# A change to a kernel

A Trainium2 kernel in Tile for eight cores. Each change is traced through the code before it is run; then its result is given, and at the end why.

## The inputs

From the reference program:

~~~python
D_MODEL = 1024
BATCH = 1
SEQ = 512
DEPTH = 2
GRID_W = 64
CTX_LEN = 256
N_MIXERS = 3
FFN_HIDDEN = -(-8 * D_MODEL // (3 * 256)) * 256
CONV_WIDTH = 3
MLA_HEADS = D_MODEL // 64
MLA_Q_LORA = 3 * D_MODEL // 4
MLA_KV_LORA = D_MODEL // 4
MLA_NOPE = 64
MLA_ROPE = 32
MLA_V = 64
DIFF_HEADS = 8
DIFF_HEAD_DIM = D_MODEL // (2 * DIFF_HEADS)
ROPE_THETA = 10000.0
NORM_EPS = 1e-6
Q_BLOCK = 128
kernel_name = 'hybrid_conv_mla_diffattn_dit_trunk'
~~~

## The kernel

This version passes the check below. Parts that the changes do not touch are left out, as marked.

~~~python
import ml_dtypes
import numpy as np
from concourse import bass, mybir
import concourse.tile as tile
BF = mybir.dt.bfloat16
F16 = mybir.dt.float16
F32 = mybir.dt.float32
I32 = mybir.dt.int32
ALU = mybir.AluOpType
ACT = mybir.ActivationFunctionType
AX = mybir.AxisListType
G = [list(range(8))]
N_CORES = 8
D = 1024
FS = 352
EPS = 1e-6
SC = 2.0 ** -6
MS = 64.0
MT = [(0, 128), (128, 128), (256, 96)]
def input_shard_spec():
    eight = ("core_a", "core_b", "hbm")
    return {
        "ffn_w_gate": (None, None, eight),
        "ffn_w_up": (None, None, eight),
        "ffn_w_down": (None, eight, None),
        "mla_w_q_up": (None, None, eight),
        "mla_w_kv_up": (None, None, eight),
    }
def _rope_np():
    inv = 10000.0 ** (-np.arange(0, 16, 2, dtype=np.float32) / 16)
    row = np.repeat(np.arange(8, dtype=np.float32), 64)
    col = np.tile(np.arange(64, dtype=np.float32), 8)
    ar, ac = row[:, None] * inv, col[:, None] * inv
    ang = np.concatenate([ar, ar, ac, ac], -1)
    return np.cos(ang).T.copy(), np.sin(ang).T.copy()
def _rot_np():
    m = np.zeros((32, 32), np.float32)
    for a in (0, 16):
        for i in range(8):
            m[a + 8 + i, a + i] = -1.0
            m[a + i, a + 8 + i] = 1.0
    return m
def kernel(tc, ins, outs):
    nc = tc.nc
    out = outs[0]
    V, S, P, PE = nc.vector, nc.scalar, nc.gpsimd, nc.tensor
    cos, sin = _rope_np()
    kcs = np.zeros((8, 2, 32, 64), np.float32)
    for r in range(8):
        for p in range(2):
            t = 256 * p + 32 * r
            kcs[r, p, :, 0:32] = cos[:, t:t + 32]
            kcs[r, p, :, 32:64] = sin[:, t:t + 32]
    qcs_d = nc.inline_tensor(np.ascontiguousarray(np.concatenate([cos, sin], 1)), name="qcs")
    kcs_d = nc.inline_tensor(kcs, name="kcs")
    cst = np.zeros((128, 480), np.float32)
    cst[:, 0:128] = np.eye(128)
    cst[0:64, 128:192] = 1.0 / 64
    cst[64:96, 192:224] = 1.0 / 32
    cst[0:64, 224:288] = 1.0 / 64
    cst[64:128, 288:352] = 1.0 / 64
    csh = np.zeros((128, 224), np.float16)
    csh[:, 0:128] = np.eye(128)
    csh[64:96, 128 + 64:128 + 96] = _rot_np()
    cst_np = np.concatenate([cst[:, 0:352].astype(ml_dtypes.bfloat16), csh.view(ml_dtypes.bfloat16)], 1)
    cst_d = nc.inline_tensor(np.ascontiguousarray(cst_np), name="cst")
    from contextlib import ExitStack
    ET = mybir.EngineType
    with ExitStack() as es:
        sb = es.enter_context(tc.sbuf_pool(name="sb", bufs=1))
        wk = es.enter_context(tc.sbuf_pool(name="wk", bufs=1))
        psA = es.enter_context(tc.psum_pool(name="psA", bufs=6))
        psB = es.enter_context(tc.psum_pool(name="psB", bufs=2))
        es.enter_context(tc.manual_schedule(engines={ET.PE, ET.Activation, ET.DVE, ET.SP, ET.Pool}))
        _n = [0]
        def T(shape, dt, name, tag=None, pool=sb):
            _n[0] += 1
            return pool.tile(list(shape), dt, name="%s_%d" % (name, _n[0]), tag=tag or "%s_%d" % (name, _n[0]))
        def W(shape, dt, name):
            return T(shape, dt, name, name, wk)
        def PA(shape, dt=F32):
            return T(shape, dt, "pa", "pa", psA)
        def PB(shape, dt=F32):
            return T(shape, dt, "pb", "pb", psB)
        big = []
        def load(dst, src, eng=None, deep=0):
            l = (eng or nc.sync).dma_start(out=dst, in_=src)
            if deep:
                if len(big) >= deep:
                    after(l, big[-deep])
                big.append(l)
            return l
        def after(load_inst, inst):
            tc.add_manual_dep(load_inst.ins, inst.ins.name, mybir.DependencyInfo(mybir.DependencyClass.Sync, mybir.DependencyReason.DATA), reason="order of loads")
        class Block:
            def __init__(self, name, bufs):
                self.t = {k: T(sh, dt, k, tag) for k, (sh, dt, tag) in bufs.items()}
                self.block = tc.collective(replica_groups=G, shared_outs=[t[:] for t in self.t.values()], sems=len(bufs), stream=name)
                self.cc = self.block.__enter__()
                self.sem = dict(zip(bufs, self.cc.sems))
            def send(self, k, src, repeat=None, rearrange=None):
                dst = self.t[k]
                inc = self.cc.remote_dma_broadcast_einops(dst[:], src, remote_sem=self.sem[k], repeat=repeat, rearrange=rearrange)
                self.cc.wait_inc(self.sem[k], inc, acquire=[dst[:]])
                return dst
            def close(self):
                self.block.__exit__(None, None, None)
        GATHER = dict(repeat="R p f -> S p R f")
        A2A = dict(rearrange="R p S f -> S p R f")
        kp_ = lambda ap: ap.rearrange("(k p) n -> p k n", p=128)
        col = lambda ap: ap.rearrange("(a b) -> a b", b=1)
# ... lines 112 to 114 left out
        cstb = T([128, 576], BF, "cstb")
# ... lines 116 to 122 left out
        modA = T([128, 8, 256], BF, "modA", "modA")
        load(modA[:], kp_(ins["mod_w"][0, :, bass.ds(pid * 256, 256)]))
        win = T([128, 8, 3, 128], BF, "win", "win")
        def load_x(p):
            s_ = ins["x"][0, 256 * p:256 * p + 256, :] if p < 2 else ins["ctx"][0, :, :]
            for h in range(2):
                load(xall[:, 2 * p + h, :], s_[128 * h:128 * h + 128, :])
        def load_win(j):
            load(win[:, :, j, :], kp_(ins["conv_w_in"][0, :, bass.ds(pid * 128 + 1024 * j, 128)]))
# ... lines 132 to 154 left out
        def load_ffn(l):
            wg = T([128, 8, FS], BF, "wg", "wg")
            wu = T([128, 8, FS], BF, "wu", "wu")
            wd = T([128, 3, 1024], BF, "wd", "wd")
            for w_, n_ in ((wg, "ffn_w_gate"), (wu, "ffn_w_up")):
                for h in range(2):
                    load(w_[:, 4 * h:4 * h + 4, :], kp_(ins[n_][l, 512 * h:512 * h + 512, :]), deep=3)
            load(wd[:, 0, :], ins["ffn_w_down"][l, 0:128, :], deep=3)
            load(wd[:, 1, :], ins["ffn_w_down"][l, 128:256, :], deep=3)
            load(wd[0:96, 2, :], ins["ffn_w_down"][l, 256:352, :], deep=3)
            return wg, wu, wd
        ffnw = {0: load_ffn(0)}
        vrow1 = T([48, 128], BF, "vrow1")
        load(vrow1[:], rows(ins["mod_b"][1, :]))
        gq = T([96, 1], BF, "gq")
        gk = T([128, 1], BF, "gk")
        gkr = T([96, 1], BF, "gkr")
        load(gq[0:64, :], col(ins["mla_qn_nope_g"][0, :]))
        load(gq[64:96, :], col(ins["mla_qn_rope_g"][0, :]))
        load(gk[0:64, :], col(ins["mla_kn_nope_g"][0, :]))
        load(gk[64:128, :], col(ins["mla_kn_nope_g"][0, :]))
        load(gkr[64:96, :], col(ins["mla_kn_rope_g"][0, :]))
        qcs = T([96, 2, 512], F32, "qcs", "modA")
        kct = T([96, 2, 64], F32, "kct")
        wq = T([128, 6, 192], BF, "wq")
        wkn = T([128, 2, 128], BF, "wkn")
        wv = T([128, 2, 128], BF, "wv")
        def late_loads(first):
            mod1 = T([128, 8, 768], BF, "mod1", "mod1")
            for h in range(8):
                l = load(mod1[:, h, :], ins["mod_w"][1, 128 * h:128 * h + 128, bass.ds(pid * 768, 768)], deep=3)
                if h < 3:
                    after(l, first)
            mwi = T([128, 8, 1056], BF, "mwi", "mwi")
            for h in range(8):
                load(mwi[:, h, :], ins["mla_w_in"][0, 128 * h:128 * h + 128, :], deep=3)
            load(wq[:], kp_(ins["mla_w_q_up"][0, :, :]))
            for h in range(2):
                for w_, o in ((wkn, 0), (wv, 64)):
                    load(w_[:, :, 64 * h:64 * h + 64], kp_(ins["mla_w_kv_up"][0, :, 128 * h + o:128 * h + o + 64]))
            load(qcs[64:96, :, :], qcs_d[:, :].rearrange("p (a b) -> p a b", a=2))
            load(kct[64:96, :, :], kcs_d[bass.ds(pid, 1), :, :, :].rearrange("o a p n -> p (o a) n"))
            mwo = T([128, 8, 1024], BF, "mwo", "wout")
            for h in range(8):
                load(mwo[:, h, :], ins["mla_w_out"][0, 128 * h:128 * h + 128, :], deep=3)
            return mod1, mwi, mwo
        idb = cstb[:, 0:128]
        bdq = cstb[0:96, 128:224]
        bdk = cstb[:, 224:352]
        idh = cstb[:, 352:480].bitcast(F16)
        rotm = cstb[0:96, 480:576].bitcast(F16)
        def const(shape, val, name, dt=BF):
            t = T(shape, dt, name)
            P.memset(t[:], val)
            return t
        epst = const([128, 1], EPS, "epst", F32)
        c40 = const([128, 1], 40.0, "c40", F32)
        on1024 = const([128, 128], 1.0 / 1024, "on1024")
        zb = [const([128, 258], 0.0, "zb", F32) for _ in range(3)]
        on256 = const([128, 128], 1.0 / 256, "on256")
        on32 = const([96, 128], 1.0 / 32, "on32")
        epsQ = const([128, 32], EPS * 0.75 * 1024 / 128, "epsQ")
        epsKV = const([128, 32], EPS * 256 / 128, "epsKV")
        eps32 = const([96, 32], EPS, "eps32")
        qT = [T([97, 512], F16, "qT") for _ in range(2)]
        kT = [T([97, 768], F16, "kT") for _ in range(2)]
        Va = T([128, 6, 2, 128], F16, "Va")
        P.memset(Va[:, :, 0, 64:128], 1.0)
        P.memset(Va[:, :, 1, 0:64], 1.0)
        for h in range(2):
            P.memset(kT[h][96:97, :], MS)
        nmz = [[const([128, 97], 0.0, "nmz", F16) for _ in range(4)] for _ in range(2)]
        lts = [const([128, (288, 288, 96)[p]], 0.0, "lt", F16) for p in range(3)]
        def newton(x, shape, tag):
            K1 = -0.703952253
            y0 = W(shape, I32, tag + "i")
            V.tensor_scalar(y0[:], x.bitcast(I32), -0.5, float(0x5F1FFFF9), ALU.mult, ALU.add)
            y = y0[:].bitcast(F32)
            a = W(shape, F32, tag + "a")
            V.tensor_tensor(a[:], y, y, ALU.mult)
            V.tensor_tensor(a[:], a[:], x, ALU.mult)
            y1 = W(shape, F32, tag + "y")
            V.scalar_tensor_tensor(y1[:], a[:], 2.38924456, y, ALU.subtract, ALU.mult)
            b = W(shape, F32, tag + "b")
            V.tensor_tensor(b[:], y1[:], y1[:], ALU.mult)
            V.scalar_tensor_tensor(b[:], b[:], -0.5 * K1 ** 3, x, ALU.mult, ALU.mult)
            r = W(shape, F32, tag + "r")
            V.scalar_tensor_tensor(r[:], b[:], 1.5 * K1, y1[:], ALU.add, ALU.mult)
            return r[:]
        def lnexp_rsqrt(x, shape, tag, scale=1.0, bias=True):
            l = W(shape, F32, tag)
            S.activation(l[:], x, ACT.Ln, bias=epst[0:shape[0], 0:1] if bias else 0.0, scale=scale)
            S.activation(l[:], l[:], ACT.Exp, scale=-0.5)
            return l
        def table(silu):
            S.preload_act_table_set("silu_and_others" if silu else "natural_log_exp_and_others")
        def mm(out, lhsT, rhs, k, n):
            return PE.matmul(out, lhsT=lhsT, rhs=rhs, start=(k == 0), stop=(k == n - 1))
        table(True)
        pc = PB([128, 16], BF)
        PE.transpose(pc[:], crow[:], idb[0:16, 0:16])
        scT = T([128, 8, 2], F16, "scT")
        S.activation(scT[:].rearrange("p k s -> p s k"), pc[:].rearrange("p (s k) -> p s k", s=2), ACT.Silu)
        table(False)
        b8 = lambda w, dt=F16: [128, 8, w]
        B = Block("B", {
            "fA": (b8(4), F32, None), "fB": (b8(8), F32, None),
            "rb0": (b8(32), F16, None), "rb1": (b8(32), F16, None), "rb2": (b8(32), F16, None),
            "af0": (b8(256), F16, "af0"), "af1": (b8(256), F16, "af1"), "af2": (b8(256), F16, "af2")})
        def modvec(w, nch, name, blk, key):
            loc = T([128, nch * 2], F32, name + "l")
            ps = PB([128, nch * 2])
            for j in range(nch):
                for k in range(8):
                    mm(ps[:, 2 * j:2 * j + 2], w[:, k, 128 * j:128 * j + 128], scT[:, k, :], k, 8)
            S.copy(loc[:], ps[:])
            return blk.send(key, loc[:], **GATHER)
        def addbias(full, nvec, vcol0, name):
            o = T([128, nvec * 8, 2], F32, name)
            fv = full[:].rearrange("p r (c s) -> p (r c) s", s=2)
            for s_ in range(2):
                V.tensor_tensor(o[:, :, s_], fv[:, :, s_], vcol0, ALU.add)
            return o
        def gain(vec, gcol, name):
            o = T([128, 8, 2], F32, name)
            for s_ in range(2):
                V.scalar_tensor_tensor(o[:, :, s_], vec[:, :, s_], 1.0, gcol, ALU.add, ALU.mult)
            return o
        def bc(vec, p, n=32):
            return vec[:, :, p // 2:p // 2 + 1].to_broadcast([128, 8, n])
        fA = modvec(modA, 2, "mA", B, "fA")
# ... lines 286 to 301 left out
        def trans(p, b):
            pt = PA([128, 2, 256])
            for k2 in range(2):
                for q in range(2):
                    k = 2 * b + k2
                    PE.matmul(pt[:, k2, 128 * q:128 * q + 128], lhsT=xall[:, 2 * p + q, 128 * k:128 * k + 128], rhs=diag[:, 2 * p + q, :], start=True, stop=True)
            ptx[p, b] = pt
        def evac(p, b):
            s_ = p // 2
            for k2 in range(2):
                k = 2 * b + k2
                if b % 2 == 0:
                    S.activation(aT[p][:, k, :], ptx[p, b][:, k2, :], ACT.Identity, bias=sh0[:, k, s_:s_ + 1], scale=G0[:, k, s_:s_ + 1])
                else:
                    V.tensor_scalar(aT[p][:, k, :], ptx[p, b][:, k2, :], G0[:, k, s_:s_ + 1], sh0[:, k, s_:s_ + 1], ALU.mult, ALU.add)
        vT = T([128, 128], F32, "vT")
        pcon, rby = {}, []
        def w_in(p):
            pcon[p] = (PA([128, 2, 256]), PA([128, 256]))
            for j, o in ((1, pcon[p][0][:, 0, :]), (2, pcon[p][0][:, 1, :]), (0, pcon[p][1][:])):
                for k in range(8):
                    mm(o, win[:, k, j, :], aT[p][:, k, :], k, 8)
# ... lines 324 to 390 left out
        n = 32
        def resid(h, ps, gate, name, tag=None):
            t = W([128, 8, n], F32, "rs")
            V.tensor_tensor(t[:], ps[:], gate, ALU.mult)
            o = T([128, 8, n], F32, name, tag)
            V.tensor_tensor(o[:], t[:], h[:], ALU.add)
            return o
        class NormMod:
            def __init__(self, h, gE, p):
                self.p = p
                self.sq = W([128, 8, n], BF, "sq%d" % p)
                S.activation(self.sq[:], h[:], ACT.Square)
                self.hg = W([128, 8, n], F32, "hg%d" % p)
                V.tensor_tensor(self.hg[:], h[:], gE, ALU.mult)
            def mms(self):
                self.pm = PB([128, n])
                for k in range(8):
                    mm(self.pm[:], on1024[:], self.sq[:, k, :], k, 8)
            def out(self, sE, name, newt=False):
                if newt:
                    x = W([128, n], F32, "nnx")
                    V.tensor_scalar(x[:], self.pm[:], EPS, None, ALU.add)
                    r = newton(x[:], [128, n], "nn")
                else:
                    r = lnexp_rsqrt(self.pm[:], [128, n], "nnl")[:]
                V.tensor_tensor(self.hg[:], self.hg[:], r.unsqueeze(1).to_broadcast([128, 8, n]), ALU.mult)
                a = T([128, 8, n], F16, name, "%s_%d" % (name, self.p))
                V.tensor_tensor(a[:], self.hg[:], sE, ALU.add)
                return a
        def proj_local(w, rhs_k):
            ps = PA([128, 8, n])
            for m in range(8):
                for k in range(8):
                    mm(ps[:, m, :], w[:, k, 128 * m:128 * m + 128], rhs_k(k), k, 8)
            return ps
        class FFN:
            def __init__(self, l, p, a):
                self.l, self.p = l, p
                self.af = (D_ if l else B).send("af%d" % p, a[:].rearrange("p k n -> p (k n)"), **GATHER)
                self.afv = self.af[:].rearrange("p r (k n) -> p r k n", k=8)
                self.act = T([128, 3, 8 * n], F16, "act", "act%d" % p)
                if l == 0:
                    self.part = T([128, 8, 8, n], F16, "part", "part%d" % p)
                self.ps = {}
                self.first = None
            def proj(self, m, which):
                w = ffnw[self.l][which]
                m0, mw = MT[m]
                ps = PA([128, 8, n])
                for k in range(8):
                    i = mm(ps[0:mw], w[:, k, m0:m0 + mw], self.afv[:, :, k, :], k, 8)
                    self.first = self.first or i
                self.ps[which] = ps
            def gu_exp(self, m):
                mw = MT[m][1]
                e = W([128, 8, n], F32, "sg%d" % (m % 2))
                S.activation(e[0:mw], self.ps[0][0:mw], ACT.Relu, bias=c40[0:mw, 0:1])
                S.activation(e[0:mw], e[0:mw], ACT.Exp, bias=c40[0:mw, 0:1], scale=-1.0)
                S.activation(e[0:mw], e[0:mw], ACT.Ln, bias=1.0)
                S.activation(e[0:mw], e[0:mw], ACT.Exp, scale=-1.0)
                f = lambda t: t[0:mw].rearrange("p r n -> p (r n)")
                V.scalar_tensor_tensor(f(e), f(self.ps[0]), -40.0, f(e), ALU.max, ALU.mult)
                V.scalar_tensor_tensor(self.act[0:mw, m, :], f(self.ps[1]), SC, f(e), ALU.mult, ALU.mult)
            def gu(self, m):
                mw = MT[m][1]
                sg = W([128, 8, n], F32, "sg%d" % (m % 2))
                S.activation(sg[0:mw], self.ps[0][0:mw], ACT.Silu)
                f = lambda t: t[0:mw].rearrange("p r n -> p (r n)")
                V.scalar_tensor_tensor(self.act[0:mw, m, :], f(self.ps[1]), SC, f(sg), ALU.mult, ALU.mult)
            def gateup(self, m, exp=False):
                self.proj(m, 0)
                self.proj(m, 1)
                if exp:
                    self.gu_exp(m)
                else:
                    self.gu(m)
            def down1(self, m, eng):
                wd = ffnw[self.l][2]
                pd = PA([128, 8, n])
                for k, (k0, kw) in enumerate(MT):
                    mm(pd[:].rearrange("p s n -> p (s n)"), wd[0:kw, k, 128 * m:128 * m + 128], self.act[0:kw, k, :], k, 3)
                if eng is S:
                    S.copy(self.part[:, :, m, :], pd[:])
                else:
                    V.tensor_copy(self.part[:, :, m, :], pd[:])
# ... lines 476 to 488 left out
            def send(self):
                self.rp = C_.send("rp%d" % self.p, self.part[:].rearrange("p s m n -> p s (m n)"), **A2A)
            def reduce(self):
                pr = PA([128, 8, n])
                for r in range(8):
                    mm(pr[:].rearrange("p k n -> p (k n)"), idh, self.rp[:, r, :], r, 8)
                return pr
# ... lines 496 to 502 left out
        ps0 = proj_local(cwo, lambda k: rby[0][:, k, :])
        h1[0] = resid(h0[0], ps0, bc(g1, 0), "h1", "h10")
        nr0 = NormMod(h1[0], bc(G0f, 0), 0)
        w_in(2)
        nr0.mms()
        a = nr0.out(bc(S0, 0), "a0")
        f[0] = FFN(0, 0, a)
        ps1 = proj_local(cwo, lambda k: rby[1][:, k, :])
        conv(2)
        h1[1] = resid(h0[1], ps1, bc(g1, 1), "h1", "h11")
        nr1 = NormMod(h1[1], bc(G0f, 1), 1)
        nr1.mms()
        a = nr1.out(bc(S0, 1), "a0")
        f[1] = FFN(0, 1, a)
        table(True)
        f[0].gateup(0)
        ps2 = proj_local(cwo, lambda k: rby[2][:, k, :])
        f[0].gateup(1)
        h1[2] = resid(h0[2], ps2, bc(g1, 2), "h1", "h12")
        nr2 = NormMod(h1[2], bc(G0f, 2), 2)
        f[0].gateup(2)
        nr2.mms()
        a = nr2.out(bc(S0, 2), "a0", newt=True)
        f[2] = FFN(0, 2, a)
        B.close()
        mod1, mwi, mwo = late_loads(f[0].first)
        C_ = Block("C", {
            "rp0": (b8(256), F16, "rp0"), "fM": (b8(12), F32, None), "rl0": (b8(288), F16, "modB"),
            "rp1": (b8(256), F16, "rp1"), "rl1": (b8(288), F16, "win"),
            "rp2": (b8(256), F16, "rp2"), "rl2": (b8(96), F16, None)})
        for b in range(4):
            f[0].down(b, (S, V)[b % 2])
        f[0].send()
        V.tensor_scalar(g2[:], mB[:, 24:32, :], 1.0 / SC, None, ALU.mult)
        v1 = PB([128, 48], BF)
        PE.transpose(v1[:], vrow1[:], idb[0:48, 0:48])
        vT1 = T([128, 48], F32, "vT1")
        S.copy(vT1[:], v1[:])
        gq32 = T([96, 1], F32, "gq32")
        gk32 = T([128, 1], F32, "gk32")
        gkr32 = T([96, 1], F32, "gkr32")
        S.copy(gq32[:], gq[:])
        S.copy(gk32[:], gk[:])
        S.copy(gkr32[64:96], gkr[64:96])
        gL = T([128, 256], F32, "gL")
        S.activation(gL[:, 0:192].rearrange("p (m n) -> p m n", m=6), vT[:, V_QN:V_QN + 6].unsqueeze(2).to_broadcast([128, 6, 32]), ACT.Copy, scale=0.75 ** 0.5)
        S.activation(gL[:, 192:256].rearrange("p (m n) -> p m n", m=2), vT[:, V_KVN:V_KVN + 2].unsqueeze(2).to_broadcast([128, 2, 32]), ACT.Copy)
        rL = []
        class Latents:
            def __init__(self, p, a1):
                self.p = p
                self.q = 192 if p < 2 else 0
                q = self.q
                self.pl = PA([128, q + 64])
                self.pk = PB([96, 32])
                for m in range(2):
                    for k in range(8):
                        mm(self.pl[:, q + 32 * m:q + 32 * m + 32], mwi[:, k, 768 + 128 * m:896 + 128 * m], a1[:, k, :], k, 8)
                for k in range(8):
                    mm(self.pk[64:96, :], mwi[:, k, 1024:1056], a1[:, k, :], k, 8)
                for m in range(q // 32):
                    for k in range(8):
                        mm(self.pl[:, 32 * m:32 * m + 32], mwi[:, k, 128 * m:128 * m + 128], a1[:, k, :], k, 8)
            def post(self):
                q = self.q
                self.sk = W([96, 32], BF, "sqK")
                S.activation(self.sk[64:96], self.pk[64:96], ACT.Square)
                self.sq = W([128, 256], BF, "sqL")
                S.activation(self.sq[:, 0:q + 64], self.pl[:], ACT.Square)
                self.lg = W([128, 256], F32, "lg")
                V.tensor_tensor(self.lg[:, 0:q + 64], self.pl[:], gL[:, 192 - q:256], ALU.mult)
            def norms(self, newt=False):
                q, sq, sk = self.q, self.sq, self.sk
                pm = PA([128, 96])
                PE.matmul(pm[:, 0:32], lhsT=on32[64:96, :], rhs=sk[64:96, :], start=True, stop=False)
                PE.matmul(pm[:, 0:32], lhsT=on32[64:96, :], rhs=eps32[64:96, :], start=False, stop=True)
                for m in range(2):
                    PE.matmul(pm[:, 32:64], lhsT=on256[:], rhs=sq[:, q + 32 * m:q + 32 * m + 32], start=(m == 0), stop=False)
                PE.matmul(pm[:, 32:64], lhsT=on256[:], rhs=epsKV[:], start=False, stop=True)
                w_ = 64
                if q:
                    w_ = 96
                    for m in range(6):
                        PE.matmul(pm[:, 64:96], lhsT=on1024[:], rhs=sq[:, 32 * m:32 * m + 32], start=(m == 0), stop=False)
                    PE.matmul(pm[:, 64:96], lhsT=on1024[:], rhs=epsQ[:], start=False, stop=True)
                if newt:
                    r = newton(pm[:, 0:w_], [128, w_], "nw%d" % w_)
                else:
                    r = lnexp_rsqrt(pm[:, 0:w_], [128, w_], "nl%d" % w_, bias=False)[:]
                lg, lt = self.lg, lts[self.p]
                self.kn = W([96, 32], F16, "kn")
                dst = self.kn[64:96] if q else lt[64:96, 64:96]
                V.scalar_tensor_tensor(dst, self.pk[64:96], gkr32[64:96, 0:1], r[64:96, 0:32], ALU.mult, ALU.mult)
                c3 = lambda ap, m: ap.rearrange("p (m n) -> p m n", m=m)
                V.tensor_tensor(c3(lt[:, q:q + 64], 2), c3(lg[:, q:q + 64], 2), r[:, 32:64].unsqueeze(1).to_broadcast([128, 2, 32]), ALU.mult)
                if q:
                    V.tensor_tensor(c3(lt[:, 0:192], 6), c3(lg[:, 0:192], 6), r[:, 64:96].unsqueeze(1).to_broadcast([128, 6, 32]), ALU.mult)
            def send(self):
                p, q, lt = self.p, self.q, lts[self.p]
                if q:
                    kn = self.kn
                    prk = PB([96, 32])
                    PE.matmul(prk[64:96, :], lhsT=rotm[64:96, 64:96], rhs=kn[64:96, :], start=True, stop=True)
                    k1 = W([96, 32], F32, "k1")
                    V.tensor_tensor(k1[64:96], kn[64:96], kct[64:96, p, 0:32], ALU.mult)
                    k2 = W([96, 32], F32, "k2")
                    V.tensor_tensor(k2[64:96], prk[64:96], kct[64:96, p, 32:64], ALU.mult)
                    V.tensor_tensor(lt[64:96, 256:288], k1[64:96], k2[64:96], ALU.add)
                rL.append(C_.send("rl%d" % p, lt[:], **GATHER))
        class QK:
            def __init__(self, p):
                self.p = p
                self.q = 192 if p < 2 else 0
                self.qs = slice(256 * p, 256 * p + 256)
            def k_mm(self):
                p, q, rl = self.p, self.q, rL[self.p]
                self.pkn = PA([128, 8, 32])
                for k in range(2):
                    mm(self.pkn[:], wkn[:, k, :], rl[:, :, q + 32 * k:q + 32 * k + 32], k, 2)
                self.sqk = W([128, 256], BF, "sqk")
                S.activation(self.sqk[:], self.pkn[:].rearrange("p r n -> p (r n)"), ACT.Square)
                self.kvc = W([128, 2, 256], F16, "kvc%d" % p)
                for k in range(2):
                    V.tensor_copy(self.kvc[:, k, :].rearrange("p (r n) -> p r n", r=8), rl[:, :, q + 32 * k:q + 32 * k + 32])
            def k_norm(self):
                pm = PA([128, 256])
                PE.matmul(pm[:], lhsT=bdk, rhs=self.sqk[:], start=True, stop=True)
                self.rk = lnexp_rsqrt(pm[:], [128, 256], "junkV")
            def k_out(self):
                p, q, qs = self.p, self.q, self.qs
                for h in range(2):
                    hs_ = slice(64 * h, 64 * h + 64)
                    V.scalar_tensor_tensor(kT[h][0:64, qs], self.pkn[hs_].rearrange("p r n -> p (r n)"), gk32[hs_, 0:1], self.rk[hs_, :], ALU.mult, ALU.mult)
                    V.tensor_copy(kT[h][64:96, qs].rearrange("p (r n) -> p r n", r=8), rL[p][64:96, :, q + 64:q + 96])
            def v(self):
                p = self.p
                pvv = PA([128, 2, 128])
                for t in range(2):
                    for k in range(2):
                        mm(pvv[:, t, :], self.kvc[:, k, 128 * t:128 * t + 128], wv[:, k, :], k, 2)
                S.copy(Va[:, 2 * p:2 * p + 2, 0, 0:64], pvv[:, :, 0:64])
                S.copy(Va[:, 2 * p:2 * p + 2, 1, 64:128], pvv[:, :, 64:128])
            def q_mm(self):
                rl = rL[self.p]
                self.pq = PA([96, 2, 256])
                for h in range(2):
                    for k in range(6):
                        mm(self.pq[:, h, :].rearrange("p (r n) -> p r n", r=8), wq[:, k, 96 * h:96 * h + 96], rl[:, :, 32 * k:32 * k + 32], k, 6)
                self.sqq = W([96, 512], BF, "sqq")
                S.activation(self.sqq[:], self.pq[:].rearrange("p h n -> p (h n)"), ACT.Square)
            def q_norm(self):
                pm = PA([96, 512])
                PE.matmul(pm[:], lhsT=bdq, rhs=self.sqq[:], start=True, stop=True)
                self.rq = lnexp_rsqrt(pm[:], [96, 512], "junkA")
            def q_out(self):
                for h in range(2):
                    V.scalar_tensor_tensor(qT[h][0:96, self.qs], self.pq[:, h, :], gq32[:, 0:1], self.rq[:, 256 * h:256 * h + 256], ALU.mult, ALU.mult)
            def q_rope(self):
                qs = self.qs
                prq = PA([96, 2, 256])
                for h in range(2):
                    PE.matmul(prq[:, h, :], lhsT=rotm, rhs=qT[h][0:96, qs], start=True, stop=True)
                for h in range(2):
                    t1 = W([96, 256], F32, "csb")
                    V.tensor_tensor(t1[64:96], prq[64:96, h, :], qcs[64:96, 1, qs], ALU.mult)
                    t2 = W([96, 256], F32, "y")
                    V.tensor_tensor(t2[64:96], qT[h][64:96, qs], qcs[64:96, 0, qs], ALU.mult)
                    V.tensor_tensor(qT[h][64:96, qs], t1[64:96], t2[64:96], ALU.add)
        h2 = [None] * 3
        def chain_a(p):
            pr = f[p].reduce()
            h2[p] = resid(h1[p], pr, bc(g2, p), "h2", "h0%d" % p)
            return NormMod(h2[p], bc(G1f, p), p)
        fM = modvec(mod1, 6, "m1", C_, "fM")
        f[1].gateup(0)
        m1 = addbias(fM, 6, vT1[:], "m1")
        S1 = m1[:, 0:8, :]
        G1f = gain(m1[:, 8:16, :], vT[:, V_MIX + 8:V_MIX + 16], "G1f")
        f[1].proj(1, 0)
        f[1].proj(1, 1)
        f[1].gu(1)
        f[1].proj(2, 0)
        nr = chain_a(0)
        f[1].proj(2, 1)
        f[1].gu(2)
        nr.mms()
        table(False)
        a = nr.out(bc(S1, 0), "a1")
        f[1].down(0, S)
        f[1].down(1, V)
        la = Latents(0, a)
        f[1].down(2, S)
        f[1].down1(6, S)
        f[1].down1(7, V)
        f[1].send()
        la.post()
        f[2].proj(0, 0)
        la.norms()
        f[2].proj(0, 1)
        f[2].gu_exp(0)
        la.send()
        f[2].gateup(1, True)
        nr = chain_a(1)
        f[2].proj(2, 0)
        nr.mms()
        a = nr.out(bc(S1, 1), "a1")
        f[2].proj(2, 1)
        f[2].gu_exp(2)
        la = Latents(1, a)
        la.post()
        f[2].down(0, S)
        f[2].down(1, V)
        la.norms()
        f[2].down(2, S)
        f[2].down1(6, S)
        f[2].down1(7, V)
        f[2].send()
        la.send()
        ffnw[1] = load_ffn(1)
        qk = [QK(p) for p in range(3)]
        qk[0].k_mm()
        qk[0].q_mm()
        qk[0].k_norm()
        qk[0].k_out()
        qk[0].q_norm()
        nr = chain_a(2)
        qk[0].v()
        nr.mms()
        a = nr.out(bc(S1, 2), "a1")
        qk[1].k_mm()
        qk[0].q_out()
        la = Latents(2, a)
        la.post()
        qk[1].q_mm()
        la.norms()
        la.send()
        qk[0].q_rope()
        qk[1].k_norm()
        qk[1].k_out()
        qk[1].q_norm()
        qk[1].v()
        qk[1].q_out()
        qk[1].q_rope()
        C_.close()
        D_ = Block("D", {
            "ro0": (b8(32), F16, None), "ro1": (b8(32), F16, None),
            "af0": (b8(256), F16, "af0"), "af1": (b8(256), F16, "af1"),
            "h3x0": (b8(32), F32, None), "h3x1": (b8(32), F32, None)})
        SCALE = 96.0 ** -0.5
        nm = T([128, 2, 2, 4], F32, "nm")
        def smax_lat(p, h):
            for t in (2 * p, 2 * p + 1):
                ps = PA([128, 512])
                PE.matmul(ps[:], lhsT=qT[h][0:96, 128 * t:128 * t + 128], rhs=kT[h][0:96, 0:512], start=True, stop=True)
                V.tensor_reduce(nm[:, 0, h, t:t + 1], ps[:], AX.X, ALU.max, negate=True)
        def smax_ctx(p, h):
            ps = PA([128, 2, 256])
            for t2 in range(2):
                t = 2 * p + t2
                PE.matmul(ps[:, t2, :], lhsT=qT[h][0:96, 128 * t:128 * t + 128], rhs=kT[h][0:96, 512:768], start=True, stop=True)
            V.tensor_reduce(nm[:, 1, h, 2 * p:2 * p + 2], ps[:], AX.X, ALU.max, negate=True)
        def rowmax(p, h):
            pmr = PB([97, 256])
            for t2 in range(2):
                t = 2 * p + t2
                V.tensor_scalar(nmz[h][t][:, 96:97], nm[:, 0, h, t:t + 1], nm[:, 1, h, t:t + 1], 1.0 / MS, ALU.min, ALU.mult)
                PE.matmul(pmr[:, 128 * t2:128 * t2 + 128], lhsT=nmz[h][t][:], rhs=idh, start=True, stop=True)
            V.tensor_copy(qT[h][96:97, 256 * p:256 * p + 256], pmr[96:97, :])
        oTs = [T([128, 8, 32], F16, "oT") for _ in range(2)]
        class Attend:
            def __init__(self, p, h):
                self.p, self.h = p, h
                qs = slice(256 * p, 256 * p + 256)
                self.pes = []
                for g in range(3):
                    pss = PA([128, 2, 256])
                    for j in range(2):
                        kt = 2 * g + j
                        PE.matmul(pss[:, j, :], lhsT=kT[h][0:97, 128 * kt:128 * kt + 128], rhs=qT[h][0:97, qs], start=True, stop=True)
                    pe = W([128, 2, 256], BF, "pexp%d_%d" % (g, h))
                    S.activation(pe[:], pss[:], ACT.Exp, scale=SCALE)
                    self.pes.append(pe)
            def pv(self):
                p, h = self.p, self.h
                po = PB([128, 256])
                for kt in range(6):
                    mm(po[:], Va[:, kt, h, :], self.pes[kt // 2][:, kt % 2, :], kt, 6)
                osl = slice(64 * h, 64 * h + 64)
                ssl = slice(64 - 64 * h, 128 - 64 * h)
                ri = W([128, 256], F32, "ri")
                S.activation(ri[osl, :], po[ssl, :], ACT.Ln)
                S.activation(ri[osl, :], ri[osl, :], ACT.Exp, scale=-1.0)
                V.tensor_tensor(oTs[p][osl].rearrange("p r n -> p (r n)"), po[osl, :], ri[osl, :], ALU.mult)
        def exch_o(p):
            return D_.send("ro%d" % p, oTs[p][:], **A2A)
        h3, fL, ros = [None] * 2, [None] * 2, [None] * 2
        def mid_a(p):
            ps = proj_local(mwo, lambda k: ros[p][:, k, :])
            h3[p] = resid(h2[p], ps, bc(m1[:, 16:24, :], 0), "h3", "h1%d" % p)
            return NormMod(h3[p], bc(G1ff, 0), p)
        idf = T([128, 128], F32, "idf")
        gateR = T([128, 1024], F32, "gateR", "modB")
        def gate_rows():
            g16 = T([128, 8], F16, "g16")
            V.tensor_copy(g16[:], m1[:, 40:48, 0])
            gb = T([128, 8, 128], F16, "gb", "xl")
            S.copy(gb[:], g16[:].unsqueeze(2).to_broadcast([128, 8, 128]))
            for c in range(2):
                pg = PA([128, 4, 128])
                for m in range(4):
                    PE.matmul(pg[:, m, :], lhsT=gb[:, 4 * c + m, :], rhs=idh, start=True, stop=True)
                S.copy(gateR[:, 512 * c:512 * c + 512], pg[:].rearrange("p m d -> p (m d)"))
            V.tensor_copy(idf[:], idb)
        h3x, h3T = [None] * 2, [None] * 2
        def resid_cols(p):
            h3x[p] = D_.send("h3x%d" % p, h3[p][:], **A2A)
        def resid_turn(p):
            h3T[p] = T([128, 2, 128], F32, "h3T")
            pt = PA([128, 2, 128])
            for tt in range(2):
                PE.transpose(pt[:, tt, :], h3x[p][:, 4 * tt:4 * tt + 4, :].rearrange("p r n -> p (r n)"), idf[:])
            S.copy(h3T[p][:], pt[:])
        class Out:
            def __init__(self, f_, tt):
                self.f, self.tt, self.i = f_, tt, 2 * f_.p + tt
                wd = ffnw[1][2]
                part = T([128, 8, 128], F16, "part", "partT%d" % tt)
                for c in range(2):
                    pd = PA([128, 512])
                    for k, (k0, kw) in enumerate(MT):
                        mm(pd[:], f_.act[0:kw, k, 128 * tt:128 * tt + 128], wd[0:kw, k, 512 * c:512 * c + 512], k, 3)
                    V.tensor_tensor(part[:, 4 * c:4 * c + 4, :].rearrange("p s d -> p (s d)"), pd[:], gateR[:, 512 * c:512 * c + 512], ALU.mult)
                self.rp = E_.send("rq%d" % self.i, part[:], **A2A)
            def finish(self):
                p, tt = self.f.p, self.tt
                pr = PB([128, 128])
                for r in range(8):
                    mm(pr[:], idh, self.rp[:, r, :], r, 8)
                fo = T([128, 128], BF, "fo", "fo%d" % tt)
                V.scalar_tensor_tensor(fo[:], pr[:], 1.0 / SC, h3T[p][:, tt, :], ALU.mult, ALU.add)
                rf = E_.send("rf%d" % self.i, fo[:], **GATHER)
                r0 = 256 * p + 128 * tt
                nc.sync.dma_start(out=out[0, r0:r0 + 128, :], in_=rf[:].rearrange("p r d -> p (r d)"))
        qk[2].k_mm()
        smax_lat(0, 0)
        qk[2].k_norm()
        smax_lat(0, 1)
        qk[2].k_out()
        qk[2].v()
        smax_ctx(0, 0)
        smax_ctx(0, 1)
        rowmax(0, 0)
        smax_lat(1, 0)
        a00 = Attend(0, 0)
        rowmax(0, 1)
        smax_lat(1, 1)
        a01 = Attend(0, 1)
        smax_ctx(1, 0)
        smax_ctx(1, 1)
        rowmax(1, 0)
        a00.pv()
        rowmax(1, 1)
        a10 = Attend(1, 0)
        a01.pv()
        ros[0] = exch_o(0)
        a11 = Attend(1, 1)
        a10.pv()
        G1ff = gain(m1[:, 32:40, :], vT[:, V_FFN + 8:V_FFN + 16], "G1ff")
        nr = mid_a(0)
        a11.pv()
        ros[1] = exch_o(1)
        nr.mms()
        fL[0] = FFN(1, 0, nr.out(bc(m1[:, 24:32, :], 0), "a1f"))
        resid_cols(0)
        nr = mid_a(1)
        nr.mms()
        fL[1] = FFN(1, 1, nr.out(bc(m1[:, 24:32, :], 0), "a1f"))
        resid_cols(1)
        D_.close()
        E_ = Block("E", {
            "rq0": (b8(128), F16, "part2"), "rq1": (b8(128), F16, "rp2"), "rq2": (b8(128), F16, "af2"), "rq3": (b8(128), F16, "mod1"),
            "rf0": (b8(128), BF, "part0"), "rf1": (b8(128), BF, "rp0"), "rf2": (b8(128), BF, "part1"), "rf3": (b8(128), BF, "rp1")})
        table(True)
        f0, f1 = fL
        f0.gateup(0)
        gate_rows()
        f0.gateup(1)
        f0.gateup(2)
        resid_turn(0)
        resid_turn(1)
        o0 = Out(f0, 0)
        o1 = Out(f0, 1)
        f1.gateup(0)
        o0.finish()
        f1.gateup(1)
        o1.finish()
        f1.gateup(2)
        o2 = Out(f1, 0)
        o3 = Out(f1, 1)
        o2.finish()
        o3.finish()
        E_.close()
~~~

## The check

Each version is built for the chip and then run in the instruction-level simulator with its race detector on. The run must end, and the outputs must be finite and agree with the reference within bounds. A version can fail by a data race, a semaphore race, a deadlock, NaN or inf, wrong values, a read of memory that it has not written, or a refusal by the build. The simulator fills memory that was never written with NaN and refuses most reads of bytes that still belong to an earlier tile. Tile gives a tile its slot at its first write; tiles of one tag take their slots in the order in which the code first writes them, while other ready work may be reordered; a deadlock over slots is found when the kernel is built. The race detector takes semaphore waits and drains, with what follows from them, as order. Queue order serves between TensorE's matmuls and transposes, except in the row-tile case below; on another engine it does not order a compute instruction's write after an earlier compute instruction's read, whatever the distance. It also counts as data races, when nothing orders them, two engines on one PSUM bank and 32-partition quadrant, reads included; two matmuls from different row tiles of one tiling mode into one bank and quadrant; and two Pool instructions in which different Q7 cores both read or both write the same 16 partitions, the cores being counted from each operand's start partition. A wait on an engine's compute instruction covers its earlier compute instructions. Most reads of SBUF or PSUM bytes last written under another tensor's name are refused, padding included.

## Change 1, to the kernel above

~~~diff
--- before.py
+++ after.py
@@ -51,7 +51,7 @@
             t = 256 * p + 32 * r
             kcs[r, p, :, 0:32] = cos[:, t:t + 32]
             kcs[r, p, :, 32:64] = sin[:, t:t + 32]
-    qcs_d = nc.inline_tensor(np.ascontiguousarray(np.concatenate([cos, sin], 1)), name="qcs")
+    qcs_d = nc.inline_tensor(np.ascontiguousarray(np.concatenate([cos, cos, sin, sin], 0)), name="qcs")
     kcs_d = nc.inline_tensor(kcs, name="kcs")
     cst = np.zeros((128, 480), np.float32)
     cst[:, 0:128] = np.eye(128)
@@ -64,6 +64,15 @@
     csh[64:96, 128 + 64:128 + 96] = _rot_np()
     cst_np = np.concatenate([cst[:, 0:352].astype(ml_dtypes.bfloat16), csh.view(ml_dtypes.bfloat16)], 1)
     cst_d = nc.inline_tensor(np.ascontiguousarray(cst_np), name="cst")
+    ct2 = np.zeros((128, 256), np.float32)
+    ct3 = np.zeros((128, 64), np.float16)
+    src = np.abs(_rot_np()).argmax(0)
+    for b in range(4):
+        ct2[32 * (b % 2):32 * (b % 2) + 32, 32 * b:32 * b + 32] = 1.0 / 32
+        for i in range(32):
+            ct2[64 + (i if b < 2 else src[i]), 128 + 32 * b + i] = 1.0
+            ct3[32 * b + i, 32 * (b % 2) + i] = 1.0
+    ct2_d = nc.inline_tensor(np.ascontiguousarray(np.concatenate([ct2.astype(ml_dtypes.bfloat16), ct3.view(ml_dtypes.bfloat16)], 1)), name="ct2")
     from contextlib import ExitStack
     ET = mybir.EngineType
     with ExitStack() as es:
@@ -166,15 +175,19 @@
         ffnw = {0: load_ffn(0)}
         vrow1 = T([48, 128], BF, "vrow1")
         load(vrow1[:], rows(ins["mod_b"][1, :]))
-        gq = T([96, 1], BF, "gq")
+        gq = T([128, 1], BF, "gq")
+        gqr = T([96, 1], BF, "gqr")
         gk = T([128, 1], BF, "gk")
         gkr = T([96, 1], BF, "gkr")
         load(gq[0:64, :], col(ins["mla_qn_nope_g"][0, :]))
-        load(gq[64:96, :], col(ins["mla_qn_rope_g"][0, :]))
+        load(gq[64:128, :], col(ins["mla_qn_nope_g"][0, :]))
+        load(gqr[64:96, :], col(ins["mla_qn_rope_g"][0, :]))
         load(gk[0:64, :], col(ins["mla_kn_nope_g"][0, :]))
         load(gk[64:128, :], col(ins["mla_kn_nope_g"][0, :]))
         load(gkr[64:96, :], col(ins["mla_kn_rope_g"][0, :]))
-        qcs = T([96, 2, 512], F32, "qcs", "modA")
+        qtab = T([128, 512], F32, "qtab", "modA")
+        ctb = T([128, 320], BF, "ctb")
+        wqr = T([128, 2, 12, 32], BF, "wqr")
         kct = T([96, 2, 64], F32, "kct")
         wq = T([128, 6, 192], BF, "wq")
         wkn = T([128, 2, 128], BF, "wkn")
@@ -192,14 +205,17 @@
             for h in range(2):
                 for w_, o in ((wkn, 0), (wv, 64)):
                     load(w_[:, :, 64 * h:64 * h + 64], kp_(ins["mla_w_kv_up"][0, :, 128 * h + o:128 * h + o + 64]))
-            load(qcs[64:96, :, :], qcs_d[:, :].rearrange("p (a b) -> p a b", a=2))
+            load(qtab[:], qcs_d[:, :])
+            load(ctb[:], ct2_d[:, :])
             load(kct[64:96, :, :], kcs_d[bass.ds(pid, 1), :, :, :].rearrange("o a p n -> p (o a) n"))
             mwo = T([128, 8, 1024], BF, "mwo", "wout")
             for h in range(8):
                 load(mwo[:, h, :], ins["mla_w_out"][0, 128 * h:128 * h + 128, :], deep=3)
             return mod1, mwi, mwo
         idb = cstb[:, 0:128]
-        bdq = cstb[0:96, 128:224]
+        bdr = ctb[0:64, 0:128]
+        gperm = ctb[64:96, 128:256]
+        hsum = ctb[:, 256:320].bitcast(F16)
         bdk = cstb[:, 224:352]
         idh = cstb[:, 352:480].bitcast(F16)
         rotm = cstb[0:96, 480:576].bitcast(F16)
@@ -216,13 +232,14 @@
         epsQ = const([128, 32], EPS * 0.75 * 1024 / 128, "epsQ")
         epsKV = const([128, 32], EPS * 256 / 128, "epsKV")
         eps32 = const([96, 32], EPS, "eps32")
-        qT = [T([97, 512], F16, "qT") for _ in range(2)]
-        kT = [T([97, 768], F16, "kT") for _ in range(2)]
+        qT2 = T([97, 2, 512], F16, "qT")
+        kT2 = T([97, 2, 768], F16, "kT")
+        qT = [qT2[:, h, :] for h in range(2)]
+        kT = [kT2[:, h, :] for h in range(2)]
         Va = T([128, 6, 2, 128], F16, "Va")
         P.memset(Va[:, :, 0, 64:128], 1.0)
         P.memset(Va[:, :, 1, 0:64], 1.0)
-        for h in range(2):
-            P.memset(kT[h][96:97, :], MS)
+        P.memset(kT2[96:97, :, :], MS)
         nmz = [[const([128, 97], 0.0, "nmz", F16) for _ in range(4)] for _ in range(2)]
         lts = [const([128, (288, 288, 96)[p]], 0.0, "lt", F16) for p in range(3)]
         def newton(x, shape, tag):
@@ -538,7 +555,7 @@
         PE.transpose(v1[:], vrow1[:], idb[0:48, 0:48])
         vT1 = T([128, 48], F32, "vT1")
         S.copy(vT1[:], v1[:])
-        gq32 = T([96, 1], F32, "gq32")
+        gq32 = T([128, 1], F32, "gq32")
         gk32 = T([128, 1], F32, "gk32")
         gkr32 = T([96, 1], F32, "gkr32")
         S.copy(gq32[:], gq[:])
@@ -621,53 +638,67 @@
                     mm(self.pkn[:], wkn[:, k, :], rl[:, :, q + 32 * k:q + 32 * k + 32], k, 2)
                 self.sqk = W([128, 256], BF, "sqk")
                 S.activation(self.sqk[:], self.pkn[:].rearrange("p r n -> p (r n)"), ACT.Square)
-                self.kvc = W([128, 2, 256], F16, "kvc%d" % p)
-                for k in range(2):
-                    V.tensor_copy(self.kvc[:, k, :].rearrange("p (r n) -> p r n", r=8), rl[:, :, q + 32 * k:q + 32 * k + 32])
             def k_norm(self):
                 pm = PA([128, 256])
                 PE.matmul(pm[:], lhsT=bdk, rhs=self.sqk[:], start=True, stop=True)
                 self.rk = lnexp_rsqrt(pm[:], [128, 256], "junkV")
-            def k_out(self):
+            def k_rope(self):
                 p, q, qs = self.p, self.q, self.qs
                 for h in range(2):
+                    P.tensor_copy(kT[h][64:96, qs].rearrange("p (r n) -> p r n", r=8), rL[p][64:96, :, q + 64:q + 96])
+            def k_out(self):
+                for h in range(2):
                     hs_ = slice(64 * h, 64 * h + 64)
-                    V.scalar_tensor_tensor(kT[h][0:64, qs], self.pkn[hs_].rearrange("p r n -> p (r n)"), gk32[hs_, 0:1], self.rk[hs_, :], ALU.mult, ALU.mult)
-                    V.tensor_copy(kT[h][64:96, qs].rearrange("p (r n) -> p r n", r=8), rL[p][64:96, :, q + 64:q + 96])
+                    V.scalar_tensor_tensor(kT[h][0:64, self.qs], self.pkn[hs_].rearrange("p r n -> p (r n)"), gk32[hs_, 0:1], self.rk[hs_, :], ALU.mult, ALU.mult)
             def v(self):
-                p = self.p
+                p, q, rl = self.p, self.q, rL[self.p]
                 pvv = PA([128, 2, 128])
                 for t in range(2):
                     for k in range(2):
-                        mm(pvv[:, t, :], self.kvc[:, k, 128 * t:128 * t + 128], wv[:, k, :], k, 2)
+                        mm(pvv[:, t, :], rl[:, 4 * t:4 * t + 4, q + 32 * k:q + 32 * k + 32], wv[:, k, :], k, 2)
                 S.copy(Va[:, 2 * p:2 * p + 2, 0, 0:64], pvv[:, :, 0:64])
                 S.copy(Va[:, 2 * p:2 * p + 2, 1, 64:128], pvv[:, :, 64:128])
-            def q_mm(self):
+            def q_nope(self):
                 rl = rL[self.p]
-                self.pq = PA([96, 2, 256])
-                for h in range(2):
-                    for k in range(6):
-                        mm(self.pq[:, h, :].rearrange("p (r n) -> p r n", r=8), wq[:, k, 96 * h:96 * h + 96], rl[:, :, 32 * k:32 * k + 32], k, 6)
-                self.sqq = W([96, 512], BF, "sqq")
+                self.pq = PA([128, 2, 256])
+                for k in range(6):
+                    mm(self.pq[:, 0, :].rearrange("p (r n) -> p r n", r=8), wq[:, k, :].rearrange("p (h d) -> p h d", h=2)[:, :, 0:64], rl[:, :, 32 * k:32 * k + 32], k, 6)
+            def q_rope(self):
+                rl = rL[self.p]
+                for k in range(6):
+                    mm(self.pq[:, 1, :].rearrange("p (r n) -> p r n", r=8), wqr[:, :, 2 * k:2 * k + 2, :], rl[:, :, 32 * k:32 * k + 32], k, 6)
+                self.sqq = W([128, 512], BF, "sqq")
                 S.activation(self.sqq[:], self.pq[:].rearrange("p h n -> p (h n)"), ACT.Square)
             def q_norm(self):
-                pm = PA([96, 512])
-                PE.matmul(pm[:], lhsT=bdq, rhs=self.sqq[:], start=True, stop=True)
-                self.rq = lnexp_rsqrt(pm[:], [96, 512], "junkA")
+                pm = PA([128, 2, 256])
+                PE.matmul(pm[:, 0, :], lhsT=bdk, rhs=self.sqq[:, 0:256], start=True, stop=True)
+                PE.matmul(pm[:, 1, :], lhsT=bdr, rhs=self.sqq[0:64, 256:512], start=True, stop=True)
+                self.rq = lnexp_rsqrt(pm[:].rearrange("p h n -> p (h n)"), [128, 512], "junkA")
+            def q_tab(self):
+                self.qr = W([128, 256], F32, "csb")
+                V.tensor_tensor(self.qr[:], self.pq[:, 1, :], qtab[:, self.qs], ALU.mult)
             def q_out(self):
+                qr = W([128, 256], F16, "y")
+                V.tensor_tensor(qr[:], self.qr[:], self.rq[:, 256:512], ALU.mult)
                 for h in range(2):
-                    V.scalar_tensor_tensor(qT[h][0:96, self.qs], self.pq[:, h, :], gq32[:, 0:1], self.rq[:, 256 * h:256 * h + 256], ALU.mult, ALU.mult)
-            def q_rope(self):
-                qs = self.qs
-                prq = PA([96, 2, 256])
+                    hs_ = slice(64 * h, 64 * h + 64)
+                    V.scalar_tensor_tensor(qT[h][0:64, self.qs], self.pq[hs_, 0, :], gq32[hs_, 0:1], self.rq[hs_, 0:256], ALU.mult, ALU.mult)
+                self.prq = PA([96, 2, 256])
                 for h in range(2):
-                    PE.matmul(prq[:, h, :], lhsT=rotm, rhs=qT[h][0:96, qs], start=True, stop=True)
-                for h in range(2):
-                    t1 = W([96, 256], F32, "csb")
-                    V.tensor_tensor(t1[64:96], prq[64:96, h, :], qcs[64:96, 1, qs], ALU.mult)
-                    t2 = W([96, 256], F32, "y")
-                    V.tensor_tensor(t2[64:96], qT[h][64:96, qs], qcs[64:96, 0, qs], ALU.mult)
-                    V.tensor_tensor(qT[h][64:96, qs], t1[64:96], t2[64:96], ALU.add)
+                    PE.matmul(self.prq[64:96, h, :], lhsT=hsum[:, 32 * h:32 * h + 32], rhs=qr[:], start=True, stop=True)
+                S.copy(qT2[64:96, :, self.qs], self.prq[64:96, :, :])
+        def turn_tables():
+            w4 = wq[:].rearrange("p k (h d) -> p (k h) d", h=2)
+            P.tensor_copy(wqr[:, 0], w4[:, :, 64:96])
+            t_ = wqr[:, 1].rearrange("p c (a b i) -> p c a b i", a=2, b=2)
+            f_ = w4[:, :, 64:96].rearrange("p c (a b i) -> p c a b i", a=2, b=2)
+            P.tensor_scalar(t_[:, :, :, 0, :], f_[:, :, :, 1, :], -1.0, None, ALU.mult)
+            P.tensor_copy(t_[:, :, :, 1, :], f_[:, :, :, 0, :])
+            pg = PB([128, 1])
+            PE.matmul(pg[:], lhsT=gperm, rhs=gqr[64:96, :], start=True, stop=True)
+            g_ = T([128, 1], F32, "gqp")
+            S.copy(g_[:], pg[:])
+            P.tensor_scalar(qtab[:], qtab[:], g_[:, 0:1], None, ALU.mult)
         h2 = [None] * 3
         def chain_a(p):
             pr = f[p].reduce()
@@ -695,6 +726,7 @@
         f[1].down1(6, S)
         f[1].down1(7, V)
         f[1].send()
+        turn_tables()
         la.post()
         f[2].proj(0, 0)
         la.norms()
@@ -721,28 +753,32 @@
         ffnw[1] = load_ffn(1)
         qk = [QK(p) for p in range(3)]
         qk[0].k_mm()
-        qk[0].q_mm()
+        qk[0].q_nope()
         qk[0].k_norm()
+        qk[0].q_rope()
+        qk[0].k_rope()
+        qk[0].q_tab()
         qk[0].k_out()
+        nr = chain_a(2)
         qk[0].q_norm()
-        nr = chain_a(2)
         qk[0].v()
         nr.mms()
         a = nr.out(bc(S1, 2), "a1")
         qk[1].k_mm()
+        qk[1].k_rope()
         qk[0].q_out()
         la = Latents(2, a)
         la.post()
-        qk[1].q_mm()
+        qk[1].q_nope()
+        qk[1].k_norm()
         la.norms()
         la.send()
-        qk[0].q_rope()
-        qk[1].k_norm()
+        qk[1].q_rope()
+        qk[1].q_tab()
         qk[1].k_out()
         qk[1].q_norm()
         qk[1].v()
         qk[1].q_out()
-        qk[1].q_rope()
         C_.close()
         D_ = Block("D", {
             "ro0": (b8(32), F16, None), "ro1": (b8(32), F16, None),
@@ -843,10 +879,11 @@
                 rf = E_.send("rf%d" % self.i, fo[:], **GATHER)
                 r0 = 256 * p + 128 * tt
                 nc.sync.dma_start(out=out[0, r0:r0 + 128, :], in_=rf[:].rearrange("p r d -> p (r d)"))
+        smax_lat(0, 0)
         qk[2].k_mm()
-        smax_lat(0, 0)
+        qk[2].k_rope()
+        smax_lat(0, 1)
         qk[2].k_norm()
-        smax_lat(0, 1)
         qk[2].k_out()
         qk[2].v()
         smax_ctx(0, 0)
@@ -873,18 +910,21 @@
         ros[1] = exch_o(1)
         nr.mms()
         fL[0] = FFN(1, 0, nr.out(bc(m1[:, 24:32, :], 0), "a1f"))
+        table(True)
         resid_cols(0)
+        f0 = fL[0]
         nr = mid_a(1)
+        f0.proj(0, 0)
         nr.mms()
-        fL[1] = FFN(1, 1, nr.out(bc(m1[:, 24:32, :], 0), "a1f"))
+        f0.proj(0, 1)
+        fL[1] = FFN(1, 1, nr.out(bc(m1[:, 24:32, :], 0), "a1f", newt=True))
+        f0.gu(0)
         resid_cols(1)
         D_.close()
         E_ = Block("E", {
             "rq0": (b8(128), F16, "part2"), "rq1": (b8(128), F16, "rp2"), "rq2": (b8(128), F16, "af2"), "rq3": (b8(128), F16, "mod1"),
             "rf0": (b8(128), BF, "part0"), "rf1": (b8(128), BF, "rp0"), "rf2": (b8(128), BF, "part1"), "rf3": (b8(128), BF, "rp1")})
-        table(True)
-        f0, f1 = fL
-        f0.gateup(0)
+        f1 = fL[1]
         gate_rows()
         f0.gateup(1)
         f0.gateup(2)
~~~

### Trace

1. Hunks in order.
- `qcs_d` becomes [128,512], rows cos, cos, sin, sin. New `ct2_d` is 256 BF columns plus 64 F16 columns.
- `gq` grows to 128 rows. `gqr`, `ctb` and `wqr` are new. `qtab` [128,512] F32 takes tag "modA" from `qcs`.
- `late_loads` fills `qtab` and `ctb`. `bdr`, `gperm` and `hsum` replace `bdq`.
- `qT2`/`kT2` join two heads in one tile each, with one memset of row 96.
- QK is rewritten: `kvc` is gone, `k_rope` runs on Pool, q is split into nope and rope halves, and `turn_tables` is new.
- The call order changes in blocks C and D. `table(True)` and `f0.proj(0, …)` move before `D_.close()`, with `newt=True` for the second norm.

2. Constants. `_rot_np` column a+i has -1 at row a+8+i, and column a+8+i has 1 at row a+i. So `src[0]`=8, `src[8]`=0 and `src[31]`=23. `gperm` column 32b+i picks g[i] for b<2 and g[src[i]] for b=2,3. `wqr[:, 1]` puts minus the second eight in the first and the first eight in the second, which is the same rotation. Stationary `wqr[:, :, 2 * k:2 * k + 2, :]` flattens to h0 plain, h1 plain, h0 turned, h1 turned, matching the cos, cos, sin, sin rows. At k=0 it takes c=0,1, at k=3 c=6,7, at k=5 c=10,11; c=(k h).

3. Norm and sum. `bdr` column block b reads rows 32(b%2)..+31 at 1/32, so all four blocks get the rms of their plain head; rows 64–127 of the squares are not used. The norm is common to plain and turned values, and the gain is in `qtab`, so qr sums correctly: `hsum[:, 32h:32h+32]` adds blocks h and h+2. The nope half uses `bdk`, 1/64 per head, and `gq` rows 64–127, copied on to `gq32`, are written by the second `load(gq[64:128, :]…)`. The algebra agrees with the old rotation.

4. Who writes the new names first? `ctb` and `qtab` are loaded whole. `gqr[64:96]` is loaded, and only those rows are read. `wqr[:, 0]` is written by a copy, and `wqr[:, 1]` by two strided halves covering b=0 and b=1. `g_` is written by `S.copy`. `qT2` rows 0–63 come from V, 64–95 from `S.copy`, 96 from `rowmax`; `kT2` rows 0–63 from V, 64–95 from Pool, 96 from the memset. `smax_lat(0, 0)` now precedes `qk[2].k_mm()` but reads only columns 0:512, written by qk[0] and qk[1]. No unwritten byte is read.

5. Operands. `pg` is PSUM, and Pool would be barred from it; ScalarE evacuates it first, so Pool sees only SBUF. `hsum` and `qr` are F16 with K=128; output rows 64–95 are column tile 64. `gperm` and `gqr` both start at 64. `v()` uses stationary `rl[:, 4t:4t+4, …]`, 4×32=128 tokens in r,n order, the order `kvc` had. In `q_out` the head 1 inputs all start at partition 64. Every tile stays at 2 KiB or less in a bank.

6. Accumulation in `pq`: `q_nope` closes its six-matmul group before `q_rope` issues its start. The Trainium skill's PSUM page says a start clears bits over the bank, not data; columns 0–255 keep their finished sums. The same holds for `prq` and `pm`, whose groups are single matmuls. `pm` receives K=128 and K=64 matmuls: these are two tiling modes, not two row tiles of one mode, and queue order serves.

7. Could the six "pa" slots lock? Order: pkn0, pq0, k_norm pm, reduce pr, q_norm pm, pvv0, then pkn1 needs a free slot, and pkn0 is last read by `k_out` before it. prq0 needs a free slot too: pq0's last readers are the two V writes just above it. Then Latents pl, pq1, k_norm pm, norms pm; q_norm1 pm needs a free slot, and pkn1 is read by `k_out` before; then pvv1, prq1. The two smax tiles next need two free slots, and pq1 and a norm's tile are both read already. No reader lies behind its own waiter. Late on, mid ps and two proj tiles are live: three.

8. "pb" slots: nr pm, pk0, pg, prk0. pg needs the nr pm, read in `nr.out`; prk0 needs a free slot: pg is read by `S.copy` in `turn_tables`, and pk0 in `la.norms()`, both before `la.send()`. This closes too.

9. Single-buffer W tags. "csb": qr0 is read in `qk[0].q_out()`, before `qk[1].q_tab()`. "junkA": rq0 is read there also, before `qk[1].q_norm()`. "junkV": `k_out` of 0 precedes the moved `qk[1].k_norm()`. "sqk" is read by each `k_norm` before the next `k_mm`. "y" is read by the prq matmuls. None has a live overlap.

10. Pool races. `turn_tables` operands all start at partition 0. `k_rope` reads and writes from partition 64, so its cores 0 and 1 serve 64–95, which cores 4 and 5 served in `turn_tables`. Does a pair touch the same bytes? `k_rope` reads only `rL[p]` and writes `kT2` rows 64–95; no start-0 Pool instruction touches either. The `kT2` memset is row 96 only. Read by partition alone, as the check states it, the rule also meets the starting code, where memset of `kT[h][96:97, :]` (core 0) neighbours whole-tile memsets (core 6) with no shared data; that code passes, so such pairs are likely ordered by Tile's waits. Within `turn_tables`, g_ crosses from ScalarE with a Tile wait, and `wq` is read by the same cores each time.

11. PSUM banks: ScalarE's Square and V's `q_tab` both read `pq`; Tile serializes any same-bank pair of engines within a tensor. Writes to different partitions of `kT2` by V and Pool do not overlap.

12. Waiting on collectives: Pool's `k_rope(1)` waits for rl1, sent by `la.send()` before `ffnw[1]`; it sits ahead of the rl2 send but needs nothing from it. `k_rope(2)` needs rl2 only. `f0.proj` waits for af0, sent in D before it. No core waits on a later send.

13. Activation tables: after the moved `table(True)`, ScalarE runs Square, copies and Silu; the second norm is `newton` on V; the last Ln/Exp is the first `nr.out`, before it. `a11.pv()` is earlier. `Square` under the Silu set also occurs in `chain_a(0)`.

14. Space: three `kvc` tiles of 1024 bytes go; `ctb` 640 and `wqr` 1536 come, with a few small columns. `qtab` is 2048 bytes in the 4096-byte "modA" slot. The total does not grow materially.

15. No fault has been found. The riskiest new access is Pool's `k_rope` at partitions 64–95 beside start-0 Pool work; its operands, `kT[h][64:96, qs]` and `rL[p][64:96, …]`, share no bytes with that work, and for the partition rule it likely relies on Tile's waits, as the starting code's memsets do. The forecast is that the version passes.

Verdict before the run: it passes the check (chance of passing: 77 in 100).

### Result

The version was refused by the build.

~~~text
AssertionError: matmul: the stationary operand (lhsT) lowers to [[1152, 128], [96, 2], [1, 64]], which must be a [K, M] pattern with exactly one free dimension (got 3 dims including the partition dim); slice or rearrange lhsT so its free dims merge (the compiler back end: "RHS AP can only have one free dimension")
~~~

## Trying a fix

The message names a stationary operand [[1152, 128], [96, 2], [1, 64]]. `wq` has 6 × 192 = 1152 elements per partition; `q_nope` splits a 192-column row into two heads 96 apart and keeps 64 of each, so the two runs cannot merge. That new `lhsT` sets off the refusal. Two more new ones have the same slip: `wqr[:, :, 2 * k:2 * k + 2, :]` lowers to [384, 2], [1, 64], and in `v()` `rl[:, 4 * t:4 * t + 4, ...]` steps 288 or 96 between runs of 32. Each can be given one run of 128 columns. Loading `wq` as nope, nope, rope, rope and storing `wqr` per k as plain then turned supplies two without further copies. The third rests on the removed `kvc`, so those lines return, under tag "ri" to spare space.

~~~diff
--- before.py
+++ after.py
@@ -188,5 +188,5 @@
         qtab = T([128, 512], F32, "qtab", "modA")
         ctb = T([128, 320], BF, "ctb")
-        wqr = T([128, 2, 12, 32], BF, "wqr")
+        wqr = T([128, 6, 128], BF, "wqr")
         kct = T([96, 2, 64], F32, "kct")
         wq = T([128, 6, 192], BF, "wq")
@@ -202,5 +202,7 @@
             for h in range(8):
                 load(mwi[:, h, :], ins["mla_w_in"][0, 128 * h:128 * h + 128, :], deep=3)
-            load(wq[:], kp_(ins["mla_w_q_up"][0, :, :]))
+            for h in range(2):
+                load(wq[:, :, 64 * h:64 * h + 64], kp_(ins["mla_w_q_up"][0, :, 96 * h:96 * h + 64]))
+                load(wq[:, :, 128 + 32 * h:160 + 32 * h], kp_(ins["mla_w_q_up"][0, :, 96 * h + 64:96 * h + 96]))
             for h in range(2):
                 for w_, o in ((wkn, 0), (wv, 64)):
@@ -639,4 +641,7 @@
                 self.sqk = W([128, 256], BF, "sqk")
                 S.activation(self.sqk[:], self.pkn[:].rearrange("p r n -> p (r n)"), ACT.Square)
+                self.kvc = W([128, 2, 256], F16, "ri")
+                for k in range(2):
+                    V.tensor_copy(self.kvc[:, k, :].rearrange("p (r n) -> p r n", r=8), rl[:, :, q + 32 * k:q + 32 * k + 32])
             def k_norm(self):
                 pm = PA([128, 256])
@@ -652,9 +657,9 @@
                     V.scalar_tensor_tensor(kT[h][0:64, self.qs], self.pkn[hs_].rearrange("p r n -> p (r n)"), gk32[hs_, 0:1], self.rk[hs_, :], ALU.mult, ALU.mult)
             def v(self):
-                p, q, rl = self.p, self.q, rL[self.p]
+                p = self.p
                 pvv = PA([128, 2, 128])
                 for t in range(2):
                     for k in range(2):
-                        mm(pvv[:, t, :], rl[:, 4 * t:4 * t + 4, q + 32 * k:q + 32 * k + 32], wv[:, k, :], k, 2)
+                        mm(pvv[:, t, :], self.kvc[:, k, 128 * t:128 * t + 128], wv[:, k, :], k, 2)
                 S.copy(Va[:, 2 * p:2 * p + 2, 0, 0:64], pvv[:, :, 0:64])
                 S.copy(Va[:, 2 * p:2 * p + 2, 1, 64:128], pvv[:, :, 64:128])
@@ -663,9 +668,9 @@
                 self.pq = PA([128, 2, 256])
                 for k in range(6):
-                    mm(self.pq[:, 0, :].rearrange("p (r n) -> p r n", r=8), wq[:, k, :].rearrange("p (h d) -> p h d", h=2)[:, :, 0:64], rl[:, :, 32 * k:32 * k + 32], k, 6)
+                    mm(self.pq[:, 0, :].rearrange("p (r n) -> p r n", r=8), wq[:, k, 0:128], rl[:, :, 32 * k:32 * k + 32], k, 6)
             def q_rope(self):
                 rl = rL[self.p]
                 for k in range(6):
-                    mm(self.pq[:, 1, :].rearrange("p (r n) -> p r n", r=8), wqr[:, :, 2 * k:2 * k + 2, :], rl[:, :, 32 * k:32 * k + 32], k, 6)
+                    mm(self.pq[:, 1, :].rearrange("p (r n) -> p r n", r=8), wqr[:, k, :], rl[:, :, 32 * k:32 * k + 32], k, 6)
                 self.sqq = W([128, 512], BF, "sqq")
                 S.activation(self.sqq[:], self.pq[:].rearrange("p h n -> p (h n)"), ACT.Square)
@@ -689,8 +694,7 @@
                 S.copy(qT2[64:96, :, self.qs], self.prq[64:96, :, :])
         def turn_tables():
-            w4 = wq[:].rearrange("p k (h d) -> p (k h) d", h=2)
-            P.tensor_copy(wqr[:, 0], w4[:, :, 64:96])
-            t_ = wqr[:, 1].rearrange("p c (a b i) -> p c a b i", a=2, b=2)
-            f_ = w4[:, :, 64:96].rearrange("p c (a b i) -> p c a b i", a=2, b=2)
+            P.tensor_copy(wqr[:, :, 0:64], wq[:, :, 128:192])
+            t_ = wqr[:, :, 64:128].rearrange("p k (c b i) -> p k c b i", b=2, i=8)
+            f_ = wq[:, :, 128:192].rearrange("p k (c b i) -> p k c b i", b=2, i=8)
             P.tensor_scalar(t_[:, :, :, 0, :], f_[:, :, :, 1, :], -1.0, None, ALU.mult)
             P.tensor_copy(t_[:, :, :, 1, :], f_[:, :, :, 0, :])
~~~

All three stationary operands become single runs of 128 elements, with heads, turned halves and tokens in the order used before. The restored copy takes the 1024-byte "ri" slot, idle until `a00.pv()`; each `v()` reads it before the next `k_mm` writes, so neither space nor slot order should suffer. The Pool halves still have three free dims. The remaining risk is a second fault hidden by the build's early stop, in Pool's start-64 `k_rope` or the reordered block D. Chance of passing: 77 in 100.

The patched version passed the check.

The run confirms that one-run stationary operands satisfy the build and that the whole patched version passes; it was not run on a chip. The patch cures the fault. It gives up the removal of `kvc`: VectorE makes its two copies per part again, and one "ri" slot holds each next copy until the previous `v()` has read it. That "ri" is "idle until `a00.pv()`" guesses at left-out lines. No hunk was tested alone.

## Why change 1 failed

The rule that decides the case comes from the build's message: a matmul's stationary operand has one free dimension, after merging. Before the change three things kept to it: each head's `wq` slice was one run of 96 columns, no `wqr` existed, and `kvc` packed the received tokens into one row before `v()` used them as `lhsT`. The refusal names the first operand only; that the other two would be refused as well is arithmetic, not run.

On a chip. The build refuses this version, so no program exists and nothing reaches a chip.

The trace in hindsight. Step 5 went wrong. It says "`v()` uses stationary `rl[:, 4t:4t+4, …]`, 4×32=128 tokens in r,n order" and checks only size and order, though its heading is operands. Step 2 says that the `wqr` slice "flattens" to four blocks; that is the column order, not the address pattern. `q_nope`'s `wq` operand, the first refused, was visited by no step.

Printed hints existed. The starting kernel feeds `rl` only as a moving operand, and copies it to `kvc` before using it as `lhsT`; its `wq[:, k, 96 * h:96 * h + 96]` is one run. Step 14 books the loss of `kvc` as a space saving without asking why the copy existed.

Step 15's riskiest access was therefore misplaced: `k_rope` stands unchanged in the patched version, which passed.

To carry over. When a change rewrites a matmul's `lhsT` or removes a copy that packed it, write out the operand's [step, count] list and merge the free dims: outside the DoubleRow modes, more than one left is refused by the build, whatever the column count.
